# A change to a kernel

A Trainium2 kernel in raw Bass. Each change is traced through the code before it is run; then its result is given, and at the end why.

## The inputs

From the reference program:

~~~python
D_MODEL = 2048
BATCH = 1
SEQ = 256
DEPTH = 1
CHUNK = 64
H_A = 8
DK_A = 128
DV_A = 128
D_A = H_A * DK_A
H_B = 8
DH_B = 128
D_B = H_B * DH_B
N_PAST_CHUNKS = 8
BAND = N_PAST_CHUNKS + 1
REL_FUTURE = CHUNK - 1
REL_PAST = 2 * CHUNK - 1
N_REL = REL_FUTURE + REL_PAST + 1
D_FF = -(-8 * D_MODEL // (3 * 256)) * 256
N_IN = 4 * D_A + 3 * D_B + 2 * D_MODEL
EPS = 1e-6
N_MIXERS = 3
EXPAND = 2
D_INNER = EXPAND * D_MODEL
CHUNK_2 = 128
A_GROUPS = 8
A_GROUP_DIM = D_INNER // A_GROUPS
B_GROUPS = 8
B_GROUP_DIM = D_INNER // B_GROUPS
POOL_WINDOWS = (2, 4, 8, 16)
C_GROUPS = len(POOL_WINDOWS)
C_GROUP_DIM = D_INNER // C_GROUPS
_drawn_inputs = setup_inputs
def setup_inputs(seed=0):
    out = dict(first_inputs(seed))
    for name, value in second_inputs(seed + 1).items():
        if name != "x":
            out[name + "_2"] = value
    return out
def setup_inputs(seed=0):
    import zlib
    import numpy as np
    out = dict(_drawn_inputs(seed))
    spreads = {}
    factors = {'b_gate': 8.0,
     'norm_mix': 5.113,
     'norm_ffn': 15.246,
     'hgrn_lb_logits': 2.679,
     'hgrn_out_gain': 7.382,
     'q_gain': 8.0,
     'k_gain': 8.0,
     'rel_bias': 22.373,
     'a_v_gain_2': 59.624,
     'a_norm_2': 8.0,
     'a_b_s_2': 8.0}
    for name, (base, spread) in spreads.items():
        noise = np.random.default_rng([zlib.crc32(name.encode()), seed]).standard_normal(out[name].shape)
        drawn = base * np.exp(spread * noise) if base else spread * noise
        out[name] = __import__('jax').numpy.asarray(drawn.astype(out[name].dtype))
    for name, factor in factors.items():
        out[name] = (out[name] * factor).astype(out[name].dtype)
    return out
~~~

## The kernel

This version passes the check below. Parts that the changes do not touch are left out, as marked.

~~~python
from contextlib import ExitStack
import concourse.bass as bass
from concourse import mybir
ALU = mybir.AluOpType
ACT = mybir.ActivationFunctionType
F32 = mybir.dt.float32
F32R = mybir.dt.float32r
AX_X = mybir.AxisListType.X
P = 128
T = 256
TB = T // P
D = 2048
DT = D // P
H = 8
DH = 128
DM = H * DH
CHUNK = 64
N_REL = 191
REL_FUTURE = CHUNK - 1
FF = 5632
FT = FF // P
E2 = 4096
ET = E2 // P
G = 8
EPS = 1e-6
NEG = -3.0e38
LN_MIN = 2.0 ** -64
NB = 512
UK = 2
RING = 4
LEVELS = 8
MASKED = 7
EXT = 384
class Segment:
    def __init__(self, weights, form, steps, rows, first, stride, operand):
        self.w, self.form, self.steps, self.units = weights, form, steps, rows // (UK * P)
        self.first, self.stride = first, stride
        self.operand = operand
        self.pair = 2 * self.units
        assert self.pair % RING == 0
class Chain:
    def __init__(self, eng, sem):
        self.eng, self.sem, self.base, self.step, self.at = eng, sem, 0, 0, 0
    def value(self):
        return self.at + self.base if not self.step else self.step[0] * self.step[1] + (self.base + self.at)
    def link(self, instruction):
        instruction.then_inc(self.sem, 1)
        self.at += 1
        self.eng.wait_ge(self.sem, self.value())
    def enter(self, i, per):
        self.base, self.at, self.step = self.base + self.at, 0, (i, per)
    def leave(self, steps):
        assert self.at == self.step[1], (self.at, self.step[1])
        self.base, self.at, self.step = self.base + steps * self.step[1], 0, 0
def build(nc, x, w_in, b_gate, norm_mix, norm_ffn, lb_logits, out_gain, q_gain, k_gain, rel_bias,
# ... lines 56 to 58 left out
    with ctx:
        top = [(nc.sbuf_base + 63) // 64 * 64]
        def at(name, shape, offset, dt=F32):
            return nc.alloc_sbuf_tensor_at(name, [P] + shape, dt, offset=offset)
        def size(shape):
            n = 4
            for s in shape:
                n *= s
            return n
        def new(name, shape, dt=F32):
            offset = top[0]
            top[0] += (size(shape) + 31) // 32 * 32
            return at(name, shape, offset, dt)
        raw = new("raw", [RING, UK, NB])
        w_hi = new("w_hi", [RING, UK, NB], F32R)
        w_lo = new("w_lo", [RING, UK, NB], F32R)
        a_at = top[0]
        a_hi = new("a_hi", [DT, T], F32R)
        a_lo = new("a_lo", [DT, T], F32R)
        x_t = new("x_t", [DT, T])
        x_fin = at("x_fin", [TB, D], a_at)
        gain_fin = at("gain_fin", [D], a_at + size([TB, D]))
        shared = top[0]
        top[0] += 88 * 1024
        KB = 1024
        qf = at("qf", [2 * H, T], shared)
        q_a = qf[:, 0:H]
        f_a = qf[:, H:2 * H]
# ... lines 87 to 111 left out
        wide4 = wide[:].rearrange("p a t -> p (a t)")
# ... lines 113 to 139 left out
        eps_c, gq_c = small[:, 0:1], small[:, 1:2]
        ssx, rx = small[:, 2:4], small[:, 4:6]
        mneg, psum_, rsum = small[:, 6:8], small[:, 8:10], small[:, 10:12]
        rv, rf = small[:, 12:14], small[:, 14:16]
        ssv = small[:, 16:32].rearrange("p (b g) -> p b g", b=TB)
        ssf = small[:, 32:40].rearrange("p (b g) -> p b g", b=TB)
        tot = small[:, 40:42]
        mpos = small[:, 42:44]
# ... lines 148 to 150 left out
        gp = ctx.enter_context(nc.psum_tensor("gp", [P, 2, 2, NB], F32))
        mx = ctx.enter_context(nc.psum_tensor("mx", [P, 4, NB], F32))
        ext = nc.dram_tensor("ext", [H, EXT], F32, kind="Internal").ap()
        hankel = nc.dram_tensor("hankel", [H, P, T], F32, kind="Internal").ap()
        def sem(name):
            return ctx.enter_context(nc.semaphore(name))
# ... lines 157 to 159 left out
        unit_used = sem("unit_used")
# ... lines 161 to 164 left out
        scale_ready = sem("scale_ready")
# ... lines 166 to 186 left out
        sums = sem("sums")
# ... lines 188 to 190 left out
        evac_v = sem("evac_v")
# ... lines 192 to 224 left out
        sv_used = sem("sv_used")
        v_one_in = sem("v_one_in")
        mixer_ready = sem("mixer_ready")
        fin_turned = sem("fin_turned")
        fin_copied = sem("fin_copied")
        gain_in = sem("gain_in")
        out_ready = sem("out_ready")
        out_done = sem("out_done")
        a_op, ff_op, y_op = (a_hi, a_lo), (ff_hi, ff_lo), (y_hi, y_lo)
        ya_op, m_op = (ya_hi, ya_lo), (m_hi, m_lo)
        S = [
            Segment(w_in, "T", 2, D, (0, NB), 2 * NB, a_op),
            Segment(w_in, "N", 2, D, (2 * DM, 2 * DM + NB), 4 * DM, a_op),
# ... lines 238 to 248 left out
        QF, IV, GQK, GATES, PROJ_A, PROJ_B, OUT, FFN_IN, FFN_OUT, V_IN, UG_IN, Y_OUT = range(len(S))
        unit0, block0 = [0], [0]
# ... lines 251 to 253 left out
        OPS = {QF: DT, PROJ_A: H, PROJ_B: H, OUT: DT, FFN_IN: DT, FFN_OUT: FT, V_IN: DT, Y_OUT: ET}
        ALONE = (QF, FFN_IN, FFN_OUT, V_IN, Y_OUT)
# ... lines 256 to 260 left out
        def after(k, i, units):
            return i * S[k].pair + (unit0[k] + units)
        block = ctx.enter_context(nc.Block())
        @block.sync
        def _(sp):
            for b in range(TB):
                sp.dma_start(x_tok[:, b], x[b * P:(b + 1) * P, :]).then_inc(x_in[b], 16)
            def load(k, i):
                s = S[k]
                for j in range(s.pair):
                    if (k, i) != (0, 0) or j >= RING:
                        sp.wait_ge(lo_ready, after(k, i, j + 1 - RING))
                    u = j % s.units
                    c = s.first[j // s.units]
                    src = s.w[u * UK * P:(u + 1) * UK * P, bass.ds(i * s.stride + c, NB)]
                    sp.dma_start(raw[:, j % RING], src.rearrange("(k p) n -> p k n", p=P)).then_inc(
                        raw_in[j % RING], 16)
            load(0, 0)
            with sp.Fori(1, S[0].steps) as i:
                load(0, i)
            for k in range(1, len(S)):
                with sp.Fori(0, S[k].steps) as i:
                    load(k, i)
            sp.wait_ge(unit_used, unit0[Y_OUT])
            sp.dma_start(gain_fin[:], final_norm.partition_broadcast(P)).then_inc(gain_in, 16)
            for b in range(TB):
                sp.wait_ge(out_ready, b + 1)
                sp.dma_start(out[b * P:(b + 1) * P, :], x_fin[:, b]).then_inc(out_done, 16)
            sp.wait_ge(out_done, 16 * TB)
        @block.gpsimd
        def _(pool):
            own = Chain(pool, gp_self)
            own.link(pool.memset(ident[:], 0.0))
            own.link(pool.memset(flip[:], 0.0))
            pool.affine_select(out=ident[:], in_=ident[:], compare_op=ALU.not_equal, fill=1.0, base=0,
# ... lines 296 to 320 left out
            def weigh(h, buf):
                pool.wait_ge(e_ready, h + 1)
                pool.tensor_copy(key_head[buf][:], keys[:, bass.ds(h, 1)].rearrange("p a t -> p (a t)")).then_inc(head_ready, 1)
                for l in range(LEVELS):
                    w = 1 << l
                    two = decay[buf][:, l].rearrange("p (b h j) -> p b h j", h=2, j=w)
                    qh = q_a[:, bass.ds(h, 1)].rearrange("p a (b h j) -> p (a b) h j", h=2, j=w)
                    kh = keys[:, bass.ds(h, 1)].rearrange("p a (b h j) -> p (a b) h j", h=2, j=w)
                    pool.tensor_tensor(two[:, :, 1, :], two[:, :, 1, :], qh[:, :, 1, :], ALU.mult)
                    last = pool.tensor_tensor(two[:, :, 0, :], two[:, :, 0, :], kh[:, :, 0, :], ALU.mult)
                last.then_inc(qk_ready, 1)
            def head_values(h, which):
                pool.wait_ge(pv_done, h + (H * which + 1))
                pool.tensor_copy(v_head[:], val[:, which, :, bass.ds(h * DH, DH)]).then_inc(v_ready, 1)
# ... lines 335 to 356 left out
            pool.dma_start(ws_raw[:], a_w_s.rearrange("g p q -> p g q")).then_inc(ws_in, 16)
            pool.wait_ge(sums, 1)
            pool.dma_start(bs_all[:].rearrange("p g n -> p (g n)"), a_b_s.partition_broadcast(P)).then_inc(bs_in, 16)
            with pool.Fori(0, G) as g:
                pool.wait_ge(sv_done, g + 1)
                pool.tensor_copy(v_one[:], v_g[:, bass.ds(g, 1)].rearrange("p a b n -> p (a b) n")).then_inc(v_one_in, 1)
        @block.scalar
        def _(act):
            own = Chain(act, act_self)
            def split(slot, use, used):
                act.wait_ge(raw_in[slot], use)
                if used is not None:
                    act.wait_ge(unit_used, used)
                act.activation(w_hi[:, slot], raw[:, slot], ACT.Copy).then_inc(hi_ready, 1)
            def step(k, i, evac, last=False, mid=None):
                s = S[k]
                for j in range(s.pair):
                    if not (last and j >= s.pair - RING):
                        n = unit0[k] + RING + j
                        split(j % RING, i * (16 * s.pair // RING) + 16 * (n // RING + 1),
                              after(k, i, j + 1))
                    if j % s.units == s.units - 1:
                        b = j // s.units
                        act.wait_ge(unit_used, after(k, i, j + 1))
                        evac(i, b)
                    if mid is not None:
                        mid(i, j)
            def run(k, evac, per=0, final=False, mid=None, begin=0, end=None):
                steps = (S[k].steps if end is None else end) - final
                if steps - begin == 1 and not final:
                    step(k, begin, evac, mid=mid)
                    return
                with act.Fori(begin, steps) as i:
                    own.enter(i - begin if begin else i, per)
                    step(k, i, evac, mid=mid)
                    own.leave(steps - begin)
                if final:
                    step(k, steps, evac, last=True)
            def none(i, b):
                pass
            act.dma_start(vec_rows[0:DT, 0], norm_mix.rearrange("(r n) -> r n", n=P)).then_inc(gain_mix_in, 16)
            act.wait_ge(x_in[0], 16)
            own.link(act.activation(wide4, x_tok[:, 0], ACT.Square, accum_out=ssx[:, 0:1]))
            act.wait_ge(vec_ready, 1)
            for g in range(8):
                act.wait_ge(turned, g + 1)
                for m in (2 * g, 2 * g + 1):
                    act.activation(a_hi[:, m], mx[:, g % 4, (m % 2) * T:(m % 2 + 1) * T], ACT.Copy, scale=col(GAIN_MIX + m))
                act.activation(x_t[:, 2 * g:2 * g + 2].rearrange("p m t -> p (m t)"), mx[:, g % 4], ACT.Copy).then_inc(
                    turned_out, 1)
                if g % 2:
# ... lines 408 to 411 left out
            act.sem_inc(exp_done, 1)
            def rms(dst, src, dim):
                return act.activation(dst, src, ACT.Sqrt, scale=1.0 / dim, bias=eps_c[0:dst.shape[0]])
            def x_root(i, j):
                if j == 1:
                    own.link(act.activation(wide4, x_tok[:, 1], ACT.Square, accum_out=ssx[:, 1:2]))
                if j == 2:
                    rms(rx, ssx, D).then_inc(x_rooted, 1)
            run(QF, none, mid=x_root, end=1)
            run(QF, none, begin=1)
            act.wait_ge(x_inverse, 1)
            def copied(k):
                for b in range(2):
                    act.wait_ge(bank_free[b], 1 + block0[k + 1] // 2)
            def decay_exp(h, buf):
                act.wait_ge(z_ready, h + 1)
                act.activation(decay[buf][:], decay[buf][:], ACT.Exp).then_inc(e_ready, 1)
            def hgrn_first(i, j):
                if j == 0:
                    copied(QF)
                    act.activation(wide[:], q_a, ACT.Sigmoid).then_inc(sig_ready, 1)
                if j == 1:
                    act.activation(f_a, f_a, ACT.Sigmoid).then_inc(sig_ready, 1)
                if j == 4:
                    act.wait_ge(pre_ready, 1)
                    act.activation(f_a, f_a, ACT.Ln).then_inc(ln_ready, 1)
                if j == 11:
                    decay_exp(0, 0)
            def val_out(i, b):
                for t in range(TB):
                    ins = act.activation(val[:, bass.ds(i, 1), t, b * NB:(b + 1) * NB].rearrange("p a n -> p (a n)"), gp[:, b, t],
                                         ACT.Copy, scale=rx[:, t:t + 1])
                ins.then_inc(bank_free[b], 1)
            run(IV, val_out, mid=hgrn_first, end=1)
            run(IV, val_out, begin=1)
            def cross_copy(h):
                act.wait_ge(prod_done, h * 3 + 4)
                act.wait_ge(pv_done, h + 1)
                act.activation(p_t[:, P:2 * P], mx[:, 3, 0:P], ACT.Copy).then_inc(cross_copied, 1)
            def hgrn(i, j):
                h, u, b = i * 2 + j // 8, j % 8, j // 8
                if u == 2 and not (isinstance(i, int) and b == 1):
                    decay_exp(h + 1, 1 - b)
                if u == 5:
                    cross_copy(h)
                if u == 7:
                    act.wait_ge(pv_done, h + 2)
                    act.activation(q_a[:, bass.ds(h, 1)].rearrange("p a t -> p (a t)"), mx[:, 3, T:2 * T], ACT.Copy).then_inc(o_copied, 1)
            run(GQK, none, mid=hgrn)
            def gate_sigmoid(i, tile0):
                for m in range(4):
                    one = gates[:, bass.ds(tile0 + m, 1)]
                    ins = act.activation(one, one, ACT.Sigmoid, bias=vec[:, 0, bass.ds(tile0 + (B_GATE + m), 1)])
                ins.then_inc(gates_ready, 1)
            def gates_before(i, half):
                act.wait_ge(bank_free[half], i + (block0[GATES] // 2 + 1))
                gate_sigmoid(i, i * 8 + (4 * half - 8))
            def squares(r):
                if r:
                    act.wait_ge(ms_done, r)
                act.activation(wide[:], (q_a, q_b, k_b)[r], ACT.Square).then_inc(sq_ready, 1)
            def hgrn_end(i, j):
                hgrn(i + 3, j)
                if j == 15:
                    copied(GQK)
                    act.wait_ge(o_copied, H + 1)
                    squares(0)
# ... lines 479 to 492 left out
            def attention(i, j):
# ... lines 494 to 501 left out
                if u == 2:
                    act.wait_ge(pt_done, h + 1)
                    act.activation(p_t[:], mx[:, 1, 0:3 * P], ACT.Copy).then_inc(pt_copied, 1)
                if u == 3:
                    act.wait_ge(pv_done, h + (H + 2))
                    act.activation(g_a[:, 1, bass.ds(h, 1)].rearrange("p a t -> p (a t)"), mx[:, 3, T:2 * T], ACT.Copy).then_inc(o_copied, 1)
            run(GATES, none, mid=hgrn_end, end=1)
            run(GATES, none, mid=norms, begin=1, end=2)
            run(GATES, none, mid=attention, begin=2)
            act.wait_ge(unit_used, unit0[PROJ_A])
            act.wait_ge(o_copied, 2 * H + 1)
            for c in range(2):
                act.activation(a_hi[:, 4 * c:4 * c + 4], q_b[:, 4 * c:4 * c + 4], ACT.Copy).then_inc(op_hi, 4)
            def last_gates(i, j):
                if j == 2:
                    for b in range(2):
                        act.wait_ge(bank_free[b], block0[GATES] // 2 + 1 + S[GATES].steps)
                    gate_sigmoid(i, i * 4 + (2 * DT - 8))
            run(PROJ_A, none, mid=last_gates)
            def merged(i, b):
                act.wait_ge(evac_v, i * 2 + (b + 1))
                act.activation(m_hi[:, bass.ds(i * 8 + 4 * b, 4)], gates[:, bass.ds(i * 8 + 4 * b, 4)], ACT.Copy).then_inc(op_hi, 4)
            run(PROJ_B, merged)
            def residual(r):
                def evac(i, b):
                    act.wait_ge(evac_v, i * 2 + (5 + 4 * r + b))
                    act.activation(wide[:, 0:4], x_t[:, bass.ds(i * 8 + 4 * b, 4)], ACT.Square).then_inc(sq_ready, 1)
                return evac
            def norm_root(i, j):
                if j == 2:
                    act.wait_ge(ms_done, 4)
                    rms(rstd[:, 0], mx[:, 2, 0:T], D).then_inc(rstd_ready, 1)
            run(OUT, residual(0))
            def ffn(i, b):
                if b == 0:
                    act.wait_ge(bank_free[0], i + (block0[FFN_IN] // 2 + 2))
                    act.activation(wide[:, 0:4], wide[:, 0:4], ACT.Silu).then_inc(gated, 1)
            run(FFN_IN, ffn, mid=norm_root, end=1)
            run(FFN_IN, ffn, begin=1)
            run(FFN_OUT, residual(1))
            def v_first(i, j):
                if j == 2:
                    act.wait_ge(ms_done, 6)
                    rms(rstd[:, 0], mx[:, 2, 0:T], D).then_inc(rstd_ready, 1)
                    rms(r_tok, mx[:, 3, 0:TB], D).then_inc(rstd_ready, 1)
                if j == 6:
                    act.wait_ge(scale_ready, 1)
            def v_out(i, b):
                for t in range(TB):
                    dst = v_g[:, bass.ds(i * 2 + b, 1), t].rearrange("p a n -> p (a n)")
                    own.link(act.activation(dst, gp[:, b, t], ACT.Gelu_apprx_tanh, scale=r_tok[:, t:t + 1]))
                for t in range(TB):
                    dst = v_g[:, bass.ds(i * 2 + b, 1), t].rearrange("p a n -> p (a n)")
                    ins = act.activation(wide4[:, t * NB:(t + 1) * NB], dst, ACT.Square,
                                         accum_out=ssv[:, t, bass.ds(i * 2 + b, 1)])
                own.link(ins)
                act.sem_inc(bank_free[b], 1)
# ... lines 559 to 563 left out
            def ug(i, b):
                if b == 0:
                    act.wait_ge(bank_free[0], i + (block0[UG_IN] // 2 + 2))
                    act.activation(u_act[:], u_act[:], ACT.Gelu_apprx_tanh).then_inc(gated, 1)
                else:
                    act.wait_ge(bank_free[1], i + (block0[UG_IN] // 2 + 2))
                    act.activation(g_act[:], g_act[:], ACT.Silu).then_inc(gated, 1)
            run(UG_IN, ug)
            def x_turned(i, j):
                g = j - 1
                if 0 <= g < 8:
                    act.wait_ge(fin_turned, g + 1)
                    b, c = g // 4, g % 4
                    act.activation(x_fin[:, b, c * NB:(c + 1) * NB], mx[:, g % 4], ACT.Copy).then_inc(fin_copied, 1)
            def fin(i, b):
                for t in range(TB):
                    if t == 0:
                        act.wait_ge(evac_v, i * 2 + (13 + b))
                    own.link(act.activation(wide4[:, 0:NB], x_fin[:, t, bass.ds(i * 2 * NB + b * NB, NB)], ACT.Square,
                                            accum_out=ssf[:, t, bass.ds(i * 2 + b, 1)]))
            run(Y_OUT, fin, per=4, final=True, mid=x_turned)
            act.sem_inc(sums, 1)
            act.wait_ge(sums2, 2)
            rms(rf, tot, D).then_inc(rstd_ready, 1)
        @block.vector
        def _(dve):
            own = Chain(dve, dve_self)
            def split(slot, n):
                dve.wait_ge(hi_ready, n)
                dve.tensor_tensor(w_lo[:, slot], raw[:, slot], w_hi[:, slot], ALU.subtract).then_inc(lo_ready, 1)
            def step(k, i, evac, last=False, mid=None):
                s = S[k]
                for j in range(s.pair):
                    if not (last and j >= s.pair - RING):
                        split(j % RING, after(k, i, RING + j + 1))
                    if j % s.units == s.units - 1:
                        b = j // s.units
                        dve.wait_ge(unit_used, after(k, i, j + 1))
                        evac(i, b)
                    if mid is not None:
                        mid(i, j)
            def run(k, evac, per=0, final=False, mid=None, begin=0, end=None):
                steps = (S[k].steps if end is None else end) - final
                if steps - begin == 1 and not final:
                    step(k, begin, evac, mid=mid)
                    return
                with dve.Fori(begin, steps) as i:
                    own.enter(i - begin if begin else i, per)
                    step(k, i, evac, mid=mid)
                    own.leave(steps - begin)
                if final:
                    step(k, steps, evac, last=True)
            def none(i, b):
                pass
            dve.memset(small[:, 0:1], EPS)
            dve.memset(gp[:, 0, 0, 0:1], 0.0).then_inc(bank_free[0], 1)
            dve.memset(gp[:, 1, 0, 0:1], 0.0).then_inc(bank_free[1], 1)
            dve.memset(ones[:], 1.0)
            own.link(dve.memset(pick, 0.0))
            dve.memset(pick[:, H - 1:H], 1.0)
            dve.wait_ge(vec_t, 1)
            dve.tensor_copy(vec[:, 0, 0:DT], gp[:, 1, 0, 0:DT]).then_inc(vec_ready, 1)
            dve.wait_ge(vec_ready, 1)
            for g in range(8):
# ... lines 628 to 636 left out
            e = REL_FUTURE + 1 + N_REL
            dve.tensor_copy(ext_sb[:, e:EXT], ext_sb[:, e - 1:e].broadcast_to([H, EXT - e])).then_inc(ext_made, 1)
            dve.wait_ge(vec_t, 2)
            dve.tensor_copy(vec[:, 0, DT:ROWS0], gp[:, 1, 0, DT:ROWS0])
# ... lines 641 to 652 left out
            dve.sem_inc(p_ready, 1)
            dve.sem_inc(sv_used, 1)
            def scaled(dst, b, factors=rstd):
                dve.tensor_tensor(dst, gp[:, b].rearrange("p a (c t) -> p (a c) t", c=2), factors[:].broadcast_to([P, 4, T]),
                                  ALU.mult).then_inc(bank_free[b], 1)
            def x_inverse_(i, j):
                if j == 3:
                    dve.wait_ge(x_rooted, 1)
                    own.link(dve.reciprocal(rx, rx))
                    for b in range(TB):
                        ins = dve.tensor_scalar(scan[:, b * P:(b + 1) * P], ident[:], rx[:, b:b + 1], None, ALU.mult)
                    ins.then_inc(x_inverse, 1)
                if j == 5:
                    dve.wait_ge(x_spread, 1)
                    own.link(dve.tensor_copy(r_x[:, 0], mx[:, 2, 0:T]))
            def qf_out(i, b):
                scaled(qf[:, bass.ds(i * 8 + 4 * b, 4)], b, r_x)
            run(QF, qf_out, mid=x_inverse_, end=1)
            run(QF, qf_out, begin=1)
            def decays(h, buf, part_):
# ... lines 673 to 685 left out
                if part_ == 1:
# ... lines 687 to 690 left out
                    own.link(dve.tensor_scalar(z[:, 0:c1], scan[:, 0:c1], scan[:, c1 - 1:c1], -1.0, ALU.subtract, ALU.mult))
                    dve.tensor_scalar(z[:, 0:c1], z[:, 0:c1], scan[:, c2 - 1:c2], None, ALU.add).then_inc(z_ready, 1)
            def sums_within(h):
                lf = f_a[:, bass.ds(h, 1)].rearrange("p a t -> p (a t)")
                for c in range(T // CHUNK):
                    c0, c1 = c * CHUNK, (c + 1) * CHUNK
                    ins = dve.tensor_tensor_scan(scan[:, c0:c1], ones[:, 0:CHUNK], lf[:, c0:c1], 0.0, ALU.mult, ALU.add)
                own.link(ins)
            def scores(h, b):
                dve.wait_ge(prod_done, h * 3 + (b + 2))
                dve.wait_ge(pv_done, h + 1)
                part8 = mx[:, 0:2].rearrange("p a n -> p (a n)")
                own.link(dve.tensor_tensor(masked[:].rearrange("p l t -> p (l t)"), part8[:, 0:MASKED * P],
                                           masks[:].rearrange("p l t -> p (l t)"), ALU.mult))
                dst = p_t[:, 2 * b * P:(2 * b + 1) * P]
                own.link(dve.tensor_reduce(dst, masked[:].rearrange("p l t -> p t l"), AX_X, ALU.add))
                dve.tensor_tensor(dst[0:CHUNK, CHUNK:P], dst[0:CHUNK, CHUNK:P],
                                  part8[0:CHUNK, MASKED * P:MASKED * P + CHUNK], ALU.add).then_inc(p_ready, 1)
# ... lines 709 to 727 left out
            def hgrn(i, j):
                h, u, b = i * 2 + j // 8, j % 8, j // 8
                if u in (0, 1) and not (isinstance(i, int) and b == 1):
                    if u == 0:
                        dve.wait_ge(prod_done, h * 3 + 1)
                    decays(h + 1, 1 - b, u)
                if u in (2, 5):
                    scores(h, u // 5)
            def gqk_out(i, b):
                scaled(g_a[:, bass.ds(i, 1), 4 * b:4 * b + 4].rearrange("p a c t -> p (a c) t"), b, r_x)
            run(GQK, gqk_out, per=12, mid=hgrn)
            def hgrn_end(i, j):
                hgrn(i + 3, j)
# ... lines 741 to 780 left out
            def gate_out(i, b):
                scaled(gates[:, bass.ds(i * 8 + 4 * b, 4)], b, r_x)
# ... lines 783 to 789 left out
            def proj_a(i, b):
                g4 = gates[:, bass.ds(i * 8 + 4 * b, 4)].rearrange("p (a c) t -> p a (c t)", a=2)
                dve.tensor_tensor(g4, gp[:, b], g4, ALU.mult).then_inc(bank_free[b], 1)
            def proj_b(i, b):
                ga = gates[:, bass.ds(i * 8 + 4 * b, 4)].rearrange("p (a c) t -> p a (c t)", a=2)
                gb = gates[:, bass.ds(i * 8 + (DT + 4 * b), 4)].rearrange("p (a c) t -> p a (c t)", a=2)
                own.link(dve.tensor_tensor(gb, gp[:, b], gb, ALU.mult))
                dve.sem_inc(bank_free[b], 1)
                own.link(dve.tensor_tensor(ga, ga, gb, ALU.add))
                dve.sem_inc(evac_v, 1)
                dve.wait_ge(op_hi, i * 8 + (hi0[OUT] + 4 * b + 4))
                four = bass.ds(i * 8 + 4 * b, 4)
                dve.tensor_tensor(m_lo[:, four], gates[:, four], m_hi[:, four].bitcast(F32), ALU.subtract).then_inc(op_ready, 4)
            dve.wait_ge(gates_ready, 2 * S[GATES].steps - 2)
            run(PROJ_A, proj_a)
            dve.wait_ge(gates_ready, 2 * S[GATES].steps)
            run(PROJ_B, proj_b, per=4)
            def residual(r, gain):
                def evac(i, b):
                    x4 = x_t[:, bass.ds(i * 8 + 4 * b, 4)].rearrange("p (a c) t -> p a (c t)", a=2)
                    own.link(dve.tensor_tensor(x4, gp[:, b], x4, ALU.add))
                    dve.sem_inc(evac_v, 1)
                    dve.sem_inc(bank_free[b], 1)
                    for m in range(4):
                        one = bass.ds(i * 8 + (4 * b + m), 1)
                        ins = dve.tensor_scalar(a_hi[:, one], x_t[:, one], vec[:, 0, bass.ds(i * 8 + (gain + 4 * b + m), 1)],
                                                None, ALU.mult)
                    own.link(ins)
                    for m in range(4):
                        one = bass.ds(i * 8 + (4 * b + m), 1)
                        ins = dve.scalar_tensor_tensor(out=a_lo[:, one], in0=x_t[:, one],
                                                       scalar=vec[:, 0, bass.ds(i * 8 + (gain + 4 * b + m), 1)],
                                                       in1=a_hi[:, one].bitcast(F32), op0=ALU.mult, op1=ALU.subtract)
                    ins.then_inc(op_ready, 4)
                    dve.wait_ge(sq_ready, i * 2 + (4 + 4 * r + b))
                    own.link(dve.tensor_reduce(part[:], wide[:, 0:4].rearrange("p m t -> p t m"), AX_X, ALU.add))
                    own.link(dve.tensor_tensor(total[:], total[:], part[:], ALU.add))
                return evac
            own.link(dve.memset(total[:], 0.0))
            run(OUT, residual(0, GAIN_FFN), per=8)
            dve.sem_inc(norm_part, 1)
            def norm_inverse(i, j):
                if j == 2:
                    dve.wait_ge(rstd_ready, 4)
                    own.link(dve.reciprocal(rstd[:], rstd[:]))
            def ffn(i, b):
                if b == 0:
                    scaled(wide[:, 0:4], 0)
                    return
                scaled(wide[:, 4:8], 1)
                dve.wait_ge(bank_free[1], i + (block0[FFN_IN] // 2 + 2))
                dve.wait_ge(gated, i + 1)
                own.link(dve.tensor_tensor(wide[:, 4:8], wide[:, 4:8], wide[:, 0:4], ALU.mult))
                own.link(dve.tensor_copy(ff_hi[:, bass.ds(i * 4, 4)], wide[:, 4:8]))
                dve.tensor_tensor(ff_lo[:, bass.ds(i * 4, 4)], wide[:, 4:8], ff_hi[:, bass.ds(i * 4, 4)].bitcast(F32),
                                  ALU.subtract).then_inc(op_ready, 4)
            run(FFN_IN, ffn, mid=norm_inverse, end=1)
            run(FFN_IN, ffn, per=2, begin=1)
            own.link(dve.memset(total[:], 0.0))
            run(FFN_OUT, residual(1, GAIN_A), per=8)
            dve.sem_inc(norm_part, 1)
            def v_first(i, j):
                if j == 2:
                    dve.wait_ge(rstd_ready, 6)
                    own.link(dve.reciprocal(rstd[:], rstd[:]))
                    dve.reciprocal(r_tok, r_tok).then_inc(scale_ready, 1)
            run(V_IN, none, mid=v_first, end=1)
            run(V_IN, none, begin=1)
            dve.wait_ge(sums, 1)
            own.link(dve.tensor_reduce(tot, ssv, AX_X, ALU.add))
            dve.sem_inc(sums2, 1)
# ... lines 861 to 868 left out
            def ug(i, b):
                if b == 0:
# ... lines 871 to 879 left out
                    dve.sem_inc(sv_used, 1)
                    dve.wait_ge(gated, i * 2 + (S[FFN_IN].steps + 1))
                    own.link(dve.tensor_tensor(y_one[:], y_one[:], u_act[:], ALU.mult))
                else:
                    scaled(g_act[:], 1)
                    dve.wait_ge(gated, i * 2 + (S[FFN_IN].steps + 2))
                    own.link(dve.tensor_tensor(y_one[:], y_one[:], g_act[:], ALU.mult))
                    own.link(dve.tensor_copy(y_hi[:, bass.ds(i * 4, 4)], y_one[:]))
                    dve.tensor_tensor(y_lo[:, bass.ds(i * 4, 4)], y_one[:], y_hi[:, bass.ds(i * 4, 4)].bitcast(F32),
                                      ALU.subtract).then_inc(op_ready, 4)
            run(UG_IN, ug, per=4)
            def fin(i, b):
                if not isinstance(i, int) and b == 0:
                    dve.wait_ge(fin_copied, 8)
                xf = x_fin[:, :, bass.ds(i * 2 * NB + b * NB, NB)]
                own.link(dve.tensor_tensor(xf, gp[:, b], xf, ALU.add))
                dve.sem_inc(evac_v, 1)
                dve.sem_inc(bank_free[b], 1)
            run(Y_OUT, fin, per=2, final=True)
            dve.wait_ge(sums, 2)
            own.link(dve.tensor_reduce(tot, ssf, AX_X, ALU.add))
            dve.sem_inc(sums2, 1)
            dve.wait_ge(rstd_ready, 8)
            own.link(dve.reciprocal(rf, rf))
            dve.wait_ge(gain_in, 16)
            for b in range(TB):
                dve.scalar_tensor_tensor(out=x_fin[:, b], in0=x_fin[:, b], scalar=rf[:, b:b + 1], in1=gain_fin[:],
                                         op0=ALU.mult, op1=ALU.mult).then_inc(out_ready, 1)
        @block.tensor
        def _(pe):
            def unit(k, i, j):
                s = S[k]
                hi, lo = s.operand
                b, u, slot = j // s.units, j % s.units, j % RING
                pe.wait_ge(lo_ready, after(k, i, j + 1))
                for kk in range(UK):
                    t = u * UK + kk
                    first = u == 0 and kk == 0
                    last = u == s.units - 1 and kk == UK - 1
                    for m in range(4 if s.form == "T" else 2):
                        for p, (wp, ap) in enumerate(((w_hi, hi), (w_hi, lo), (w_lo, hi))):
                            if s.form == "T":
                                out_ = gp[:, b, m // 2, (m % 2) * T:(m % 2 + 1) * T]
                                stat, mov = wp[:, slot, kk, m * P:(m + 1) * P], ap[:, t, :]
                                start = first and m % 2 == 0 and p == 0
                            else:
                                out_ = gp[:, b, m, :]
                                stat, mov = ap[:, t, m * P:(m + 1) * P], wp[:, slot, kk, :]
                                start = first and p == 0
                            ins = pe.matmul(out_, stat, mov, start=start, stop=last and p == 2, skip_group_check=True)
                ins.then_inc(unit_used, 1)
            def step(k, i, mid):
                s = S[k]
                for j in range(s.pair):
                    if j % s.units == 0:
                        b = j // s.units
                        pe.wait_ge(bank_free[b], i + (block0[k] // 2 + 1))
                    if k in OPS:
                        pe.wait_ge(op_ready, op0[k] + (j % s.units + 1) * UK)
                    unit(k, i, j)
                    if mid is not None:
                        mid(i, j)
            def run(k, mid=None, begin=0, end=None):
                end = S[k].steps if end is None else end
                if end - begin == 1:
                    step(k, begin, mid)
                    return
                with pe.Fori(begin, end) as i:
                    step(k, i, mid)
            pe.wait_ge(consts, 2)
            pe.wait_ge(bank_free[1], 1)
            pe.wait_ge(gain_mix_in, 16)
            pe.transpose(gp[:, 1, 0, 0:DT], vec_rows[0:DT, 0], ident[0:DT, 0:DT]).then_inc(vec_t, 1)
            for g in range(8):
                if g >= 4:
# ... lines 955 to 963 left out
            pe.wait_ge(vec_ready, 1)
            pe.transpose(gp[:, 1, 0, 0:ROWS0], vec_rows[0:ROWS0, 0], ident[0:ROWS0, 0:ROWS0])
            pe.transpose(gp[:, 1, 1, 0:ROWS1], vec_rows[0:ROWS1, 1], ident[0:ROWS1, 0:ROWS1]).then_inc(vec_t, 1)
            for credit in (prod_done, pv_done, s_done, sv_done):
                pe.sem_inc(credit, 1)
            def x_spread_(i, j):
                if j == 4:
                    pe.wait_ge(x_inverse, 1)
                    pe.matmul(mx[:, 2, 0:T], ones[:], scan[:], start=True, stop=True, skip_group_check=True).then_inc(x_spread, 1)
                if j == 6:
                    pe.wait_ge(vec_ready, 2)
            run(QF, mid=x_spread_, end=1)
            run(QF, begin=1)
            run(IV)
            def level_products(h, b, buf):
# ... lines 979 to 989 left out
                pe.matmul(part8[0:CHUNK, MASKED * P:MASKED * P + CHUNK], decay[buf][:, LEVELS - 2, c0:c0 + CHUNK],
                          decay[buf][:, LEVELS - 2, c0 + CHUNK:c0 + P], start=True, stop=True,
                          skip_group_check=True).then_inc(prod_done, 1)
            def values(h):
                pe.wait_ge(v_ready, h + 1)
                pe.wait_ge(o_copied, h + 1)
                pe.matmul(mx[:, 3, T:2 * T], v_head[:, 0], p_t[:, 0:T], start=True, stop=False, skip_group_check=True)
                pe.matmul(mx[:, 3, T + P:2 * T], v_head[:, 1], p_t[:, T:3 * P], start=False, stop=True,
                          skip_group_check=True).then_inc(pv_done, 1)
# ... lines 999 to 1012 left out
            def hgrn_end(i, j):
                hgrn(i + 3, j)
# ... lines 1015 to 1030 left out
            def attention(i, j):
                h, u = (i - 2) * 4 + j // 4, j % 4
                if u == 0:
# ... lines 1034 to 1044 left out
                    pe.matmul(s_[:, P:3 * P], q_head[:, P:T], kh, start=False, stop=True,
                              skip_group_check=True).then_inc(s_done, 1)
                if u == 2:
                    pe.wait_ge(pn_ready, h + 1)
# ... lines 1049 to 1058 left out
            run(PROJ_B)
            run(OUT)
            def norm_sum(r):
                pe.wait_ge(norm_part, r + 1)
                pe.matmul(mx[:, 2, 0:T], ones[:], total[:], start=True, stop=True, skip_group_check=True).then_inc(ms_done, 1)
            def norm_ffn_sum(i, j):
                if j == 1:
                    norm_sum(0)
            run(FFN_IN, mid=norm_ffn_sum, end=1)
            run(FFN_IN, begin=1)
            run(FFN_OUT)
            def v_first(i, j):
                if j == 1:
                    norm_sum(1)
                    for t in range(TB):
                        ins = pe.matmul(mx[:, 3, t:t + 1], total[:, t * P:(t + 1) * P], ones[:, 0:1], start=True,
                                        stop=True, skip_group_check=True)
                    ins.then_inc(ms_done, 1)
                if j == 6:
                    pe.wait_ge(ws_in, 16)
                    for g in range(G):
                        ins = pe.transpose(mx[:, g // 4, (g % 4) * P:(g % 4 + 1) * P], ws_raw[:, g], ident[:])
                    ins.then_inc(ws_turned, 1)
# ... lines 1082 to 1097 left out
            def x_turn(i, j):
                g = j - 1
                if not 0 <= g < 8:
                    return
                if g == 0:
                    pe.wait_ge(sv_used, G + 1)
                if g >= 4:
                    pe.wait_ge(fin_copied, g - 3)
                b, c = g // 4, g % 4
                for m in range(4):
                    ins = pe.transpose(mx[:, g % 4, m * P:(m + 1) * P], x_t[:, 4 * c + m, b * P:(b + 1) * P], ident[:])
                ins.then_inc(fin_turned, 1)
            run(Y_OUT, mid=x_turn, end=1)
            run(Y_OUT, begin=1)
def kernel(**inputs):
# ... lines 1113 to 1117 left out
    def given(name):
        a = np.ascontiguousarray(inputs[name])
        arrays[name + "_in"] = a
        return nc.dram_tensor(name + "_in", a.shape, F32, kind="ExternalInput").ap()
    one = lambda name: given(name)[0]
    out = nc.dram_tensor("result", [1, T, D], F32, kind="ExternalOutput").ap()
# ... lines 1124 to 1131 left out
~~~

## The check

Each version is built for the chip and then run in the instruction-level simulator with its race detector on. The run must end, and the outputs must be finite and agree with the reference within bounds. A version can fail by a data race, a semaphore race, a deadlock, NaN or inf, wrong values, a read of memory that it has not written, or a refusal by the build. The simulator fills memory that was never written with NaN and refuses most reads of bytes that still belong to an earlier tile.

## Change 1, to the kernel above

~~~diff
--- before.py
+++ after.py
@@ -77,7 +77,7 @@
         a_lo = new("a_lo", [DT, T], F32R)
         x_t = new("x_t", [DT, T])
         x_fin = at("x_fin", [TB, D], a_at)
-        gain_fin = at("gain_fin", [D], a_at + size([TB, D]))
+        gain_fin = at("gain_fin", [1, D], a_at + size([TB, D]))
         shared = top[0]
         top[0] += 88 * 1024
         KB = 1024
@@ -228,7 +228,9 @@
         fin_turned = sem("fin_turned")
         fin_copied = sem("fin_copied")
         gain_in = sem("gain_in")
-        out_ready = sem("out_ready")
+        fin_squared = sem("fin_squared")
+        rows_a = sem("rows_a")
+        rows_v = sem("rows_v")
         out_done = sem("out_done")
         a_op, ff_op, y_op = (a_hi, a_lo), (ff_hi, ff_lo), (y_hi, y_lo)
         ya_op, m_op = (ya_hi, ya_lo), (m_hi, m_lo)
@@ -281,12 +283,12 @@
             for k in range(1, len(S)):
                 with sp.Fori(0, S[k].steps) as i:
                     load(k, i)
-            sp.wait_ge(unit_used, unit0[Y_OUT])
-            sp.dma_start(gain_fin[:], final_norm.partition_broadcast(P)).then_inc(gain_in, 16)
-            for b in range(TB):
-                sp.wait_ge(out_ready, b + 1)
-                sp.dma_start(out[b * P:(b + 1) * P, :], x_fin[:, b]).then_inc(out_done, 16)
-            sp.wait_ge(out_done, 16 * TB)
+            for c in range(2):
+                half = slice(c * D // 2, (c + 1) * D // 2)
+                for b, rows in ((1, rows_v), (0, rows_a)):
+                    sp.wait_ge(rows, c + 1)
+                    sp.dma_start(out[b * P:(b + 1) * P, half], x_fin[:, b, half]).then_inc(out_done, 16)
+            sp.wait_ge(out_done, 16 * 2 * TB)
         @block.gpsimd
         def _(pool):
             own = Chain(pool, gp_self)
@@ -360,6 +362,8 @@
             with pool.Fori(0, G) as g:
                 pool.wait_ge(sv_done, g + 1)
                 pool.tensor_copy(v_one[:], v_g[:, bass.ds(g, 1)].rearrange("p a b n -> p (a b) n")).then_inc(v_one_in, 1)
+            pool.wait_ge(unit_used, unit0[Y_OUT])
+            pool.dma_start(gain_fin[:, 0], final_norm.partition_broadcast(P)).then_inc(gain_in, 16)
         @block.scalar
         def _(act):
             own = Chain(act, act_self)
@@ -383,15 +387,15 @@
                         mid(i, j)
             def run(k, evac, per=0, final=False, mid=None, begin=0, end=None):
                 steps = (S[k].steps if end is None else end) - final
-                if steps - begin == 1 and not final:
+                if steps - begin == 1:
                     step(k, begin, evac, mid=mid)
-                    return
-                with act.Fori(begin, steps) as i:
-                    own.enter(i - begin if begin else i, per)
-                    step(k, i, evac, mid=mid)
-                    own.leave(steps - begin)
+                else:
+                    with act.Fori(begin, steps) as i:
+                        own.enter(i - begin if begin else i, per)
+                        step(k, i, evac, mid=mid)
+                        own.leave(steps - begin)
                 if final:
-                    step(k, steps, evac, last=True)
+                    step(k, steps, evac, last=True, mid=mid)
             def none(i, b):
                 pass
             act.dma_start(vec_rows[0:DT, 0], norm_mix.rearrange("(r n) -> r n", n=P)).then_inc(gain_mix_in, 16)
@@ -415,7 +419,7 @@
             def x_root(i, j):
                 if j == 1:
                     own.link(act.activation(wide4, x_tok[:, 1], ACT.Square, accum_out=ssx[:, 1:2]))
-                if j == 2:
+                if j == 3:
                     rms(rx, ssx, D).then_inc(x_rooted, 1)
             run(QF, none, mid=x_root, end=1)
             run(QF, none, begin=1)
@@ -528,7 +532,7 @@
                     act.activation(wide[:, 0:4], x_t[:, bass.ds(i * 8 + 4 * b, 4)], ACT.Square).then_inc(sq_ready, 1)
                 return evac
             def norm_root(i, j):
-                if j == 2:
+                if j == 4:
                     act.wait_ge(ms_done, 4)
                     rms(rstd[:, 0], mx[:, 2, 0:T], D).then_inc(rstd_ready, 1)
             run(OUT, residual(0))
@@ -540,7 +544,7 @@
             run(FFN_IN, ffn, begin=1)
             run(FFN_OUT, residual(1))
             def v_first(i, j):
-                if j == 2:
+                if j == 4:
                     act.wait_ge(ms_done, 6)
                     rms(rstd[:, 0], mx[:, 2, 0:T], D).then_inc(rstd_ready, 1)
                     rms(r_tok, mx[:, 3, 0:TB], D).then_inc(rstd_ready, 1)
@@ -571,20 +575,26 @@
             run(UG_IN, ug)
             def x_turned(i, j):
                 g = j - 1
-                if 0 <= g < 8:
+                if i == 0 and 0 <= g < 8:
                     act.wait_ge(fin_turned, g + 1)
                     b, c = g // 4, g % 4
                     act.activation(x_fin[:, b, c * NB:(c + 1) * NB], mx[:, g % 4], ACT.Copy).then_inc(fin_copied, 1)
+                if (i, j) == (1, 20):
+                    act.activation(mpos[:, 0:1], eps_c, ACT.Sqrt)
             def fin(i, b):
                 for t in range(TB):
-                    if t == 0:
-                        act.wait_ge(evac_v, i * 2 + (13 + b))
-                    own.link(act.activation(wide4[:, 0:NB], x_fin[:, t, bass.ds(i * 2 * NB + b * NB, NB)], ACT.Square,
-                                            accum_out=ssf[:, t, bass.ds(i * 2 + b, 1)]))
-            run(Y_OUT, fin, per=4, final=True, mid=x_turned)
-            act.sem_inc(sums, 1)
+                    act.wait_ge(evac_v, 13 + 2 * (2 * i + b) + t)
+                    ins = act.activation(wide4[:, t * NB:(t + 1) * NB], x_fin[:, t, (2 * i + b) * NB:(2 * i + b + 1) * NB],
+                                         ACT.Square, accum_out=ssf[:, t, 2 * i + b:2 * i + b + 1])
+                own.link(ins)
+                act.sem_inc(fin_squared, 1)
+            run(Y_OUT, fin, final=True, mid=x_turned)
             act.wait_ge(sums2, 2)
             rms(rf, tot, D).then_inc(rstd_ready, 1)
+            act.wait_ge(scale_ready, 2)
+            for c in range(2):
+                half = x_fin[:, 0, c * D // 2:(c + 1) * D // 2]
+                act.activation(half, half, ACT.Copy, scale=rf[:, 0:1]).then_inc(rows_a, 1)
         @block.vector
         def _(dve):
             own = Chain(dve, dve_self)
@@ -604,15 +614,15 @@
                         mid(i, j)
             def run(k, evac, per=0, final=False, mid=None, begin=0, end=None):
                 steps = (S[k].steps if end is None else end) - final
-                if steps - begin == 1 and not final:
+                if steps - begin == 1:
                     step(k, begin, evac, mid=mid)
-                    return
-                with dve.Fori(begin, steps) as i:
-                    own.enter(i - begin if begin else i, per)
-                    step(k, i, evac, mid=mid)
-                    own.leave(steps - begin)
+                else:
+                    with dve.Fori(begin, steps) as i:
+                        own.enter(i - begin if begin else i, per)
+                        step(k, i, evac, mid=mid)
+                        own.leave(steps - begin)
                 if final:
-                    step(k, steps, evac, last=True)
+                    step(k, steps, evac, last=True, mid=mid)
             def none(i, b):
                 pass
             dve.memset(small[:, 0:1], EPS)
@@ -656,13 +666,13 @@
                 dve.tensor_tensor(dst, gp[:, b].rearrange("p a (c t) -> p (a c) t", c=2), factors[:].broadcast_to([P, 4, T]),
                                   ALU.mult).then_inc(bank_free[b], 1)
             def x_inverse_(i, j):
-                if j == 3:
+                if j == 4:
                     dve.wait_ge(x_rooted, 1)
                     own.link(dve.reciprocal(rx, rx))
                     for b in range(TB):
                         ins = dve.tensor_scalar(scan[:, b * P:(b + 1) * P], ident[:], rx[:, b:b + 1], None, ALU.mult)
                     ins.then_inc(x_inverse, 1)
-                if j == 5:
+                if j == 6:
                     dve.wait_ge(x_spread, 1)
                     own.link(dve.tensor_copy(r_x[:, 0], mx[:, 2, 0:T]))
             def qf_out(i, b):
@@ -829,7 +839,7 @@
             run(OUT, residual(0, GAIN_FFN), per=8)
             dve.sem_inc(norm_part, 1)
             def norm_inverse(i, j):
-                if j == 2:
+                if j == 5:
                     dve.wait_ge(rstd_ready, 4)
                     own.link(dve.reciprocal(rstd[:], rstd[:]))
             def ffn(i, b):
@@ -849,7 +859,7 @@
             run(FFN_OUT, residual(1, GAIN_A), per=8)
             dve.sem_inc(norm_part, 1)
             def v_first(i, j):
-                if j == 2:
+                if j == 5:
                     dve.wait_ge(rstd_ready, 6)
                     own.link(dve.reciprocal(rstd[:], rstd[:]))
                     dve.reciprocal(r_tok, r_tok).then_inc(scale_ready, 1)
@@ -889,22 +899,34 @@
                                       ALU.subtract).then_inc(op_ready, 4)
             run(UG_IN, ug, per=4)
             def fin(i, b):
-                if not isinstance(i, int) and b == 0:
+                if (i, b) == (0, 0):
                     dve.wait_ge(fin_copied, 8)
-                xf = x_fin[:, :, bass.ds(i * 2 * NB + b * NB, NB)]
-                own.link(dve.tensor_tensor(xf, gp[:, b], xf, ALU.add))
-                dve.sem_inc(evac_v, 1)
+                for t in range(TB):
+                    xf = x_fin[:, t, (2 * i + b) * NB:(2 * i + b + 1) * NB]
+                    own.link(dve.tensor_tensor(xf, gp[:, b, t], xf, ALU.add))
+                    dve.sem_inc(evac_v, 1)
                 dve.sem_inc(bank_free[b], 1)
-            run(Y_OUT, fin, per=2, final=True)
-            dve.wait_ge(sums, 2)
+            def times_gain(n):
+                dve.wait_ge(fin_squared, n + 1)
+                cols = slice(n * NB, (n + 1) * NB)
+                return dve.tensor_tensor(x_fin[:, :, cols], x_fin[:, :, cols], gain_fin[:, :, cols].broadcast_to([P, TB, NB]), ALU.mult)
+            def fin_gain(i, j):
+                if (i, j) == (0, 24):
+                    dve.wait_ge(gain_in, 16)
+                    times_gain(0)
+                if i == 1 and j in (8, 24):
+                    times_gain(j // 16 + 1)
+            run(Y_OUT, fin, final=True, mid=fin_gain)
+            dve.wait_ge(fin_squared, 4)
             own.link(dve.tensor_reduce(tot, ssf, AX_X, ALU.add))
             dve.sem_inc(sums2, 1)
+            own.link(times_gain(3))
             dve.wait_ge(rstd_ready, 8)
             own.link(dve.reciprocal(rf, rf))
-            dve.wait_ge(gain_in, 16)
-            for b in range(TB):
-                dve.scalar_tensor_tensor(out=x_fin[:, b], in0=x_fin[:, b], scalar=rf[:, b:b + 1], in1=gain_fin[:],
-                                         op0=ALU.mult, op1=ALU.mult).then_inc(out_ready, 1)
+            dve.sem_inc(scale_ready, 1)
+            for c in range(2):
+                half = x_fin[:, 1, c * D // 2:(c + 1) * D // 2]
+                dve.tensor_scalar(half, half, rf[:, 1:2], None, ALU.mult).then_inc(rows_v, 1)
         @block.tensor
         def _(pe):
             def unit(k, i, j):
@@ -967,7 +989,7 @@
             for credit in (prod_done, pv_done, s_done, sv_done):
                 pe.sem_inc(credit, 1)
             def x_spread_(i, j):
-                if j == 4:
+                if j == 5:
                     pe.wait_ge(x_inverse, 1)
                     pe.matmul(mx[:, 2, 0:T], ones[:], scan[:], start=True, stop=True, skip_group_check=True).then_inc(x_spread, 1)
                 if j == 6:
@@ -1062,13 +1084,13 @@
                 pe.wait_ge(norm_part, r + 1)
                 pe.matmul(mx[:, 2, 0:T], ones[:], total[:], start=True, stop=True, skip_group_check=True).then_inc(ms_done, 1)
             def norm_ffn_sum(i, j):
-                if j == 1:
+                if j == 3:
                     norm_sum(0)
             run(FFN_IN, mid=norm_ffn_sum, end=1)
             run(FFN_IN, begin=1)
             run(FFN_OUT)
             def v_first(i, j):
-                if j == 1:
+                if j == 3:
                     norm_sum(1)
                     for t in range(TB):
                         ins = pe.matmul(mx[:, 3, t:t + 1], total[:, t * P:(t + 1) * P], ones[:, 0:1], start=True,
~~~

### Trace

**1. Hunks in order.**
- `gain_fin` becomes `[1, D]` at the same offset.
- `out_ready` goes; `fin_squared`, `rows_a`, `rows_v` arrive.
- SP drops the gain load and stores four halves, waiting for `out_done` 64.
- Pool loads `gain_fin[:, 0]`.
- ACT `run` handles a final segment with one earlier step as plain code, and passes `mid` to the last step.
- `x_root` 2 to 3, `norm_root` 2 to 4, ACT `v_first` 2 to 4.
- ACT `x_turned` gets an `i == 0` guard and a Sqrt into `mpos`; `fin` works per token block with `wide4[:, t*NB:...]`; a tail scales rows 0.
- DVE `run` changes alike; `x_inverse_` 3/5 to 4/6; `norm_inverse` and `v_first` 2 to 5; `fin` adds per `t`; `times_gain` is new; the tail scales rows 1.
- PE `x_spread_` 4 to 5, `norm_ffn_sum` and `v_first` 1 to 3.

**2. Trips of Y_OUT.** Rows 4096 give 16 units and a pair of 32. Columns 2048 give 2 steps. With `final`, `steps` = 1, so ACT and DVE each run `step(k, 0)` and `step(k, 1, last=True)` with Python integers. Comparisons such as `(i, j) == (0, 24)` are therefore ordinary tests. `own.enter` is not called, so `own.step` is 0 after UG_IN's `leave`, and `value()` is `at + base`, growing by one per link. The missing `per` is harmless. Non-final runs keep their old branch.

**3. Do the `evac_v` values still match?** PROJ_B gives 4, OUT 4, FFN_OUT 4: 12. DVE `fin` now increments twice per block, after `own.link` of each add. ACT waits `13 + 2 * (2 * i + b) + t`: 13, 14 for block 0, 15, 16 for block 1, 19, 20 for the last. Each names exactly the add that wrote its slice. `bank_free[b]` still rises once per block, after both linked reads of `gp[:, b, t]`.

**4. Startup of `x_fin`.** PE turns g = 0..7 at j = 1..8 of step 0. ACT copies at the same j, up to `fin_copied` 8. DVE waits for 8 at `(i, b) == (0, 0)`, j = 15. Could the newly passed `mid` repeat copies in step 1? `if i == 0 and 0 <= g < 8` prevents that.

**5. When does `times_gain` run?** Block 0 is squared by ACT at (0,15), giving `fin_squared` 1; DVE asks for 1 at (0,24). Block 1 is squared at (0,31), asked as 2 at (1,8). Block 2 is squared at (1,15), asked as 3 at (1,24), since 24 // 16 + 1 = 2. Block 3 is asked as 4 after the run. The gain thus never precedes the square of the same columns. ACT's increment follows `own.link(ins)` on the t = 1 square, the later one in a strict FIFO engine.

**6. Could these waits deadlock?** DVE at (0,24) needs ACT through j = 15. ACT there needs `unit_used` for 16 units and the adds, all issued by DVE at j = 15 or earlier. At (1,8) DVE needs ACT's end of step 0, which needs DVE's adds at (0,31). No backward edge appears.

**7. The gain data.** Pool waits `unit_used >= unit0[Y_OUT]`, so all UG_IN matmuls have finished with `a_lo`, whose first 8 KiB are `gain_fin` (`x_fin` is 16 KiB, the size of `a_hi`). Pool is past its G-trip loop, fed by UG_IN work. `gain_fin[:, 0]` is [P, D], matching the broadcast source. DVE waits `gain_in` 16 before its first use. `gain_fin[:, :, cols]` is [P, 1, 512] broadcast to [P, 2, 512], like `factors[:]` in `scaled`. Both SBUF inputs start at partition 0, so the quadrant hang described in the Trainium skill's "VectorE: DVE Perf Modes" does not arise.

**8. Unlinked products 0 to 2.** Are they complete before another reader? The Trainium skill, in "VectorE: DVE Perf Modes", warns that same-engine order alone does not make a read after write safe. Here product 2 at (1,24) is followed by the linked adds at (1,31), then the linked reduction and linked product 3. Those later completions on the in-order queue cover the earlier products before `dve.sem_inc(scale_ready, 1)` and before DVE's own scaling.

**9. Tail.** `tot` is reduced after `fin_squared` 4, linked, then `sums2`. ACT writes `rf` and signals `rstd_ready` 8, the old count. DVE links the reciprocal, then raises `scale_ready` from 1 to 2. ACT waits 2 before reading `rf[:, 0:1]` and `x_fin[:, 0]`; DVE takes only `x_fin[:, 1]`. The removed `sums` signal is replaced by `fin_squared`; Pool's `sums` wait needs only 1, which the V_IN reduction also needs.

**10. Stores.** `rows_v` and `rows_a` each rise to 2; SP waits c + 1 for each half, columns 0:1024 and 1024:2048. Four transfers give 64, and the only wait on `out_done` is for the full 16 * 2 * 2. No intermediate value is used.

**11. `wide4[:, NB:2NB]` and `mpos`.** `wide4` columns up to 1024 were used in `v_out`; now they are written while PE reads `y_hi`/`y_lo`. Allocation of `wide` is left out, though its first 512 columns were already written in that phase. Earlier DVE uses precede `evac_v` 13, and each block ends with a link before columns are reused. `mpos` is last used in attention, whose lines are partly left out; DVE's later `evac_v` signals order that ahead of (1,20). `eps_c` is set at the start.

**12. QF shift.** Pair is 16. ACT roots at j = 3, DVE inverts at 4, PE spreads after unit 5, DVE copies at 6, `qf_out` comes at 7. DVE's split at 6 needs ACT's j = 6, which needs PE unit 6, which follows the spread, which needs only DVE j = 4. PE unit 6 needs lo_ready relative 7, supplied by DVE j = 2. The order is acyclic, and `r_x` is linked before use.

**13. FFN_IN and V_IN shifts.** PE sums after unit 3, ACT roots at 4, DVE inverts at 5, first evacuation at 7. PE's sum needs `norm_part`, raised before the run. In V_IN `ms_done` reaches 6 at PE j = 3, ACT's two roots give `rstd_ready` 6, DVE raises `scale_ready` 1 at 5, and ACT waits for it at 6, before `v_out` at 7. PE's transposes at j = 6 use banks 0 and 1, whereas ACT reads 2 and 3. DVE's j = 5 split needs ACT j = 5 and PE unit 5, whose low part DVE made at j = 1.

**14. Weighing.** No fault follows from the printed lines. The riskiest access is the in-place gain product while ACT squares; `dve.wait_ge(fin_squared, n + 1)` closes it. What remains is the unseen placement of `wide`. The forecast is a pass.

Verdict before the run: it passes the check (chance of passing: 88 in 100).

### Result

The version passed the check.

## Why change 1 passed

A near version deadlocked:

~~~text
DeadlockException: Deadlock detected!
simulate(): machine quiescent with 29 timeline(s) still parked — deadlock:
  core 0 I-14469: parked on SemWait { wait: SyncWait { sync_type: semaphore, id: 105, ant_name: Some("lo_ready"), wait_mode: sem_ge_imm, wait_value: Some(726), wait_reg: None }, receive_overhead_ns: 29 }
  core 0 I-14973: parked on SemWait { wait: SyncWait { sync_type: semaphore, id: 96, ant_name: Some("barrier_Pool_Activation_PE_DVE_SP_gather"), wait_mode: sem_ge_imm, wait_value: Some(4), wait_reg: None }, receive_overhead_ns: 8 }
[cut]
~~~

From that version to this one:

~~~diff
--- before.py
+++ after.py
@@ -284,6 +284,4 @@
                 with sp.Fori(0, S[k].steps) as i:
                     load(k, i)
-            sp.wait_ge(unit_used, unit0[Y_OUT])
-            sp.dma_start(gain_fin[:, 0], final_norm.partition_broadcast(P)).then_inc(gain_in, 16)
             for c in range(2):
                 half = slice(c * D // 2, (c + 1) * D // 2)
@@ -365,4 +363,6 @@
                 pool.wait_ge(sv_done, g + 1)
                 pool.tensor_copy(v_one[:], v_g[:, bass.ds(g, 1)].rearrange("p a b n -> p (a b) n")).then_inc(v_one_in, 1)
+            pool.wait_ge(unit_used, unit0[Y_OUT])
+            pool.dma_start(gain_fin[:, 0], final_norm.partition_broadcast(P)).then_inc(gain_in, 16)
         @block.scalar
         def _(act):
~~~

The weakest place is the gain's arrival. `fin_gain` makes DVE execute `dve.wait_ge(gain_in, 16)` at `(i, j) == (0, 24)`, midway through the last segment, while DVE must still raise `lo_ready` for later weight loads. What keeps it safe is that `pool.dma_start(gain_fin[:, 0], ...)` now sits on Pool's queue, behind `pool.wait_ge(unit_used, unit0[Y_OUT])`. That wait needs only units before Y_OUT.

In the near version the load stood on SP after every `load(k, i)`. The shapes give `unit0[Y_OUT]` = 696. By its split at j = 24, DVE has raised `lo_ready` to 696 + 29 = 725. SP's load for step 1, j = 1 needs 696 + 32 + (1 + 1 - 4) = 726, exactly the value in the message. SP cannot reach the gain load, and DVE cannot make 726 without it.

The original kernel also issued the gain on SP, but DVE waited for it only after `run(Y_OUT, ...)`, when all splits were done. The rule comes from the code: each queue executes its waits in program order. The message's value fits it, though PE's unit at step 0, j = 29 also waits for 696 + 30 = 726, so the printed line alone does not name SP.

On a chip. No chip run of this version is shown, and a pass in the simulator leaves that open.

The trace in hindsight. The forecast was right, but the deciding cycle was never traced. Step 7 came closest, placing Pool past its loop and behind `unit0[Y_OUT]`. Step 6 is incomplete: at (0,24) it lists ACT's needs and leaves out `gain_in`, so SP's dependence on `lo_ready` was not weighed. Step 14 names the in-place product as riskiest, whereas the near version's run points to the gain's queue. Steps 11 and 14 rest on the left-out placement of `wide`, and step 11 on the partly left-out last use of `mpos`. The pass settles both for the simulator only.

To carry over. When a wait on a DMA moves from after a loop into it, check whether the queue issuing that DMA must first pass waits that only the waiting engine's later iterations can meet.
